# A change to a kernel

A Trainium2 kernel in Tile. Each change is traced through the code before it is run; then its result is given, and at the end why.

## The inputs

From the reference program:

~~~python
D_MODEL = 2048
BATCH = 1
SEQ = 256
DEPTH = 1
CHUNK = 64
Q_BLOCK = 128
ROPE_THETA = 10000.0
NORM_EPS = 1e-6
N_HEADS = 16
N_KV_HEADS = 4
HEAD_DIM = 128
ATTN_WIDTH = N_HEADS * HEAD_DIM
KV_WIDTH = N_KV_HEADS * HEAD_DIM
TOPK_MAX = 256
N_IDX_HEADS = 16
IDX_DIM = 64
SSM_EXPAND = 2
SSM_WIDTH = SSM_EXPAND * D_MODEL
SSM_HEAD_DIM = 64
SSM_HEADS = SSM_WIDTH // SSM_HEAD_DIM
SSM_GROUPS = 8
SSM_STATE = 128
CONV_WIDTH = 4
CONV_CH = SSM_WIDTH + 2 * SSM_GROUPS * SSM_STATE
D_FF = -(-8 * D_MODEL // (3 * 256)) * 256
IN_SIZES = (ATTN_WIDTH, KV_WIDTH, KV_WIDTH, N_IDX_HEADS * IDX_DIM, IDX_DIM, N_IDX_HEADS, SSM_WIDTH, CONV_CH, SSM_HEADS)
IN_COLS = sum(IN_SIZES)
kernel_name = 'hybrid_dsa_ssd_block'
_drawn_inputs = setup_inputs
def setup_inputs(seed: int = 0) -> dict:
    key = jax.random.key(seed)
    ks = jax.random.split(key, 20)
    f32 = jnp.float32
    L = DEPTH
    def nrm(k, shape, fan_in):
        return jax.random.normal(k, shape, f32) * (fan_in ** -0.5)
    def gain(k, shape):
        return 1.0 + 0.02 * jax.random.normal(k, shape, f32)
    dt0 = jnp.exp(jax.random.uniform(ks[8], (L, SSM_HEADS), f32, minval=math.log(1e-3), maxval=math.log(1e-1)))
    return {
        'x': jax.random.normal(ks[0], (BATCH, SEQ, D_MODEL), f32),
        'w_in': nrm(ks[1], (L, D_MODEL, IN_COLS), D_MODEL),
        'w_gate': nrm(ks[2], (L, D_MODEL, 2 * D_MODEL), D_MODEL),
        'w_attn_branch': nrm(ks[3], (L, ATTN_WIDTH, D_MODEL), ATTN_WIDTH),
        'w_ssm_branch': nrm(ks[4], (L, SSM_WIDTH, D_MODEL), SSM_WIDTH),
        'w_out': nrm(ks[5], (L, D_MODEL, D_MODEL), D_MODEL),
        'conv_w': nrm(ks[6], (L, CONV_WIDTH, CONV_CH), CONV_WIDTH),
        'conv_b': 0.02 * jax.random.normal(ks[7], (L, CONV_CH), f32),
        'dt_bias': dt0 + jnp.log(-jnp.expm1(-dt0)),
        'a_log': jnp.log(jax.random.uniform(ks[9], (L, SSM_HEADS), f32, minval=1.0, maxval=16.0)),
        'd_skip': 1.0 + 0.1 * jax.random.normal(ks[10], (L, SSM_HEADS), f32),
        'g_ssm_norm': gain(ks[11], (L, SSM_WIDTH)),
        'g_mix': gain(ks[12], (L, D_MODEL)),
        'g_ffn': gain(ks[13], (L, D_MODEL)),
        'w_ffn_in': nrm(ks[14], (L, D_MODEL, 2 * D_FF), D_MODEL),
        'w_ffn_out': nrm(ks[15], (L, D_FF, D_MODEL), D_FF),
        'g_final': gain(ks[16], (D_MODEL,)),
    }
def setup_inputs(seed=0):
    import zlib
    import numpy as np
    out = dict(_drawn_inputs(seed))
    spreads = {}
    factors = {'conv_b': 3.793, 'g_ssm_norm': 5.338, 'g_ffn': 4.174, 'g_final': 2.904}
    for name, (base, spread) in spreads.items():
        noise = np.random.default_rng([zlib.crc32(name.encode()), seed]).standard_normal(out[name].shape)
        drawn = base * np.exp(spread * noise) if base else spread * noise
        out[name] = __import__('jax').numpy.asarray(drawn.astype(out[name].dtype))
    for name, factor in factors.items():
        out[name] = (out[name] * factor).astype(out[name].dtype)
    return out
~~~

## The kernel

This version passes the check below. Parts that the changes do not touch are left out, as marked.

~~~python
import math
from contextlib import ExitStack, nullcontext
import concourse.bass as bass
import concourse.tile as tile
from concourse import mybir
from concourse._compat import with_exitstack
F32 = mybir.dt.float32
F32R = mybir.dt.float32r
AF = mybir.ActivationFunctionType
ALU = mybir.AluOpType
AX = mybir.AxisListType
P = 128
S = 256
T = S // P
D = 2048
KT = D // P
HD = 128
# ... lines 18 to 23 left out
GROUPS = 8
SH = 64
HPG = SH // GROUPS
# ... lines 27 to 33 left out
QUADS = (1, 1, 1, 0)
C_GM = 0
# ... lines 36 to 41 left out
K_ID = 0
# ... lines 43 to 52 left out
def hybrid_block(ctx, tc, xt, x, consts, cols, heads, gfin, w_a, w_i, w_m, w_g, w_ab, w_sb, w_o, w_f1, w_f2, out):
    nc = tc.nc
    cp = ctx.enter_context(tc.tile_pool(name="cp", bufs=1))
    wraw = ctx.enter_context(tc.tile_pool(name="wraw", bufs=3))
    whi = ctx.enter_context(tc.tile_pool(name="whi", bufs=4))
    wlo = ctx.enter_context(tc.tile_pool(name="wlo", bufs=4))
    big = ctx.enter_context(tc.tile_pool(name="big", bufs=11))
    mid = ctx.enter_context(tc.tile_pool(name="mid", bufs=8))
    ev = ctx.enter_context(tc.tile_pool(name="ev", bufs=2))
    sm = ctx.enter_context(tc.tile_pool(name="sm", bufs=2))
# ... lines 63 to 71 stand in the diff
        uid[0] += 1
        return f"{s}_{uid[0]}"
    def big_t(shape, dt=F32, name="b"):
        return big.tile(shape, dt, tag="s8", name=nm(name))
    def mid_t(shape, dt=F32, name="m"):
        return mid.tile(shape, dt, tag="s4", name=nm(name))
    def ev_t(shape, name):
        return ev.tile(shape, F32, tag="ev", name=nm(name))
    def tr_t(shape, name="tr"):
        return trp.tile(shape, F32, tag="tr", name=nm(name))
    def sd_t(shape, name="sd"):
        return trp.tile(shape, F32, tag="tr", name=nm(name))
# ... lines 84 to 89 left out
    def job_of(steps):
        job = [0, steps]
        jobs.append(job)
        advance(job)
        return job
    def tick(n):
        for job in list(jobs):
            job[0] -= n
            while job[0] <= 0 and job in jobs:
                advance(job)
    def finish(job):
        while job in jobs:
            advance(job)
    PRE = 3000
    hi_ops = []
    xt_sb = [big_t([P, 8, S], name="xt") for _ in range(2)]
# ... lines 106 to 112 left out
    ident = kc[:, K_ID : K_ID + P]
# ... lines 114 to 117 left out
    def ccol(base, i):
        return colp[:, base + i : base + i + 1]
# ... lines 120 to 135 left out
    xtra = []
    turn = [0]
    def hl_tiles():
        turn[0] += 1
        if xtra and turn[0] % 5 == 0:
            return xtra[0].tile([P, 1024], F32R, tag="hi", name=nm("hi")), xtra[0].tile([P, 1024], F32R, tag="lo", name=nm("lo"))
        return whi.tile([P, 1024], F32R, tag="hi", name=nm("hi")), wlo.tile([P, 1024], F32R, tag="lo", name=nm("lo"))
    def gemm(w, first, widths, nk, lhs, before=None, late=0):
        W, two = sum(widths), len(widths) == 2
        per = 1 if two else 2
        cuts = [(sum(widths[:i]), n) for i, n in enumerate(widths)]
        ps = [[], []]
# ... lines 148 to 150 left out
                ps[t] = [mm.tile([P, 512], F32, tag="mm", name=nm("mm"))[:, :n] for n in widths]
# ... lines 152 to 164 left out
                raw = wraw.tile([P, 4, 512], F32, tag="raw", name=nm("raw"))
# ... lines 166 to 204 left out
    def split(dst_hi, dst_lo, src, g=None):
        if g is None:
            nc.scalar.activation(dst_hi, src, AF.Copy)
            nc.vector.tensor_tensor(dst_lo, src, dst_hi.bitcast(F32), ALU.subtract)
        else:
            nc.scalar.activation(dst_hi, src, AF.Copy, scale=g)
            nc.vector.scalar_tensor_tensor(dst_lo, src, g, dst_hi.bitcast(F32), ALU.mult, ALU.subtract)
    def trans_split(src, dst_hi, dst_lo):
        for h in range(2):
            tp = tr_t([P, 2, S])
            for c in range(2):
                for t in range(T):
                    o = (2 * h + c) * P
                    nc.tensor.transpose(tp[:, c, t * P : (t + 1) * P], src(t, o), ident)
# ... lines 219 to 226 stand in the diff
        else:
            ks = (4 * c, 4 * c + 4)
        with tc.high_priority(PRE):
            load_xt(*ks)
# ... lines 231 to 238 stand in the diff
            return hi[i][:, j, t * P : (t + 1) * P], lo[i][:, j, t * P : (t + 1) * P]
        return f
    def lhs_quads(tiles):
        def f(k, t):
# ... lines 243 to 249 stand in the diff
        warm = sd_t([P, 512], name="warm")
        nc.tensor.matmul(warm, wz[:, :P], wz, start=True, stop=True)
    ps_a = gemm(w_a, 0, (400,), KT, lhs_u, u_chunk)[0]
    with tc.issue_after(hi_ops[-1].ins):
# ... lines 254 to 260 left out
    def rs(t):
        return rstd[:, t : t + 1]
    rope = smx.tile([P, 384], F32, tag="rope", bufs=1, name="rope")
    def rope_apply(dst, src, t, nh, half):
        cb, sb = (0, 128) if half == 64 else (256, 320)
        ct = rope[:, cb + t * half : cb + (t + 1) * half].unsqueeze(1)
        st = rope[:, sb + t * half : sb + (t + 1) * half].unsqueeze(1)
        tmp = smx.tile([P, 512], F32, tag="rtmp", name=nm("rtmp"))
        n = nh * 2 * half
        tv = tmp[:, :n].rearrange("p (h two d) -> p h two d", two=2, d=half)
        sv = src.rearrange("p (h two d) -> p h two d", two=2, d=half)
        dv = dst.rearrange("p (h two d) -> p h two d", two=2, d=half)
        sb_ = st.broadcast_to([P, nh, half])
        nc.vector.tensor_tensor(
            dst.rearrange("p (a d) -> p a d", d=half), src.rearrange("p (a d) -> p a d", d=half),
            ct.broadcast_to([P, 2 * nh, half]), ALU.mult,
        )
        nc.vector.tensor_tensor(tv[:, :, 0, :], sv[:, :, 1, :], sb_, ALU.mult)
        nc.vector.tensor_tensor(tv[:, :, 1, :], sv[:, :, 0, :], sb_, ALU.mult)
        nc.vector.tensor_tensor(dv[:, :, 0, :], dv[:, :, 0, :], tv[:, :, 0, :], ALU.subtract)
        nc.vector.tensor_tensor(dv[:, :, 1, :], dv[:, :, 1, :], tv[:, :, 1, :], ALU.add)
    widx = smx.tile([P, T, NIDX], F32, tag="widx", bufs=1, name="widx")
    dcols = cp.tile([P, 5, SH], F32, name="dcols")
# ... lines 284 to 289 left out
    def index_pairs(tok, npair, h0):
        for pr in range(npair):
# ... lines 292 to 301 stand in the diff
                tt = slice(t * P, (t + 1) * P)
# ... lines 303 to 324 stand in the diff
        for t in range(T):
            for i in range(2):
                nc.tensor.matmul(sqp[:, t : t + 1], part[:, i, t * P : (t + 1) * P], onec, start=(i == 0), stop=(i == 1))
        with tc.high_priority(PRE):
# ... lines 329 to 338 left out
        dl, e1, rest = wk0[:SH, 384:640], wk0[:SH, 640:896], wk0[:SH, 896:1024]
        r1, r2, ones, ea = wk1[:SH, 0:256], wk1[:SH, 256:512], wk1[:SH, 512:640], wk1[:SH, 640:641]
# ... lines 341 to 348 left out
        tp = tr_t([P, S])
# ... lines 350 to 353 left out
        nc.scalar.activation(e1, e1, AF.Exp, scale=-1.0)
# ... lines 355 to 363 left out
        nc.vector.tensor_scalar(e1, e1, 2.0, None, ALU.mult)
        nc.vector.scalar_tensor_tensor(r1, dl, 0.0, e1, ALU.max, ALU.add)
        nc.vector.tensor_scalar(r2, r1, ea, -1.0, ALU.mult, ALU.mult)
        nc.vector.memset(ones, 1.0)
# ... lines 368 to 373 stand in the diff
        tp = tr_t([P, S])
        for t in range(T):
            nc.tensor.transpose(tp[:, t * P : (t + 1) * P], kdup[:, t, :], ident)
        nc.vector.tensor_copy(kbd[0:64, 0, :], tp[0:64, :])
        nc.vector.tensor_copy(kbd[64:128, 1, :], tp[64:128, :])
        split(kbd_h, kbd_l, kbd)
        yield 24
# ... lines 381 to 401 stand in the diff
                nc.scalar.activation(a, tp[:, c, :], AF.Identity, scale=ccol(C_CW, 3 * 48 + ch), bias=ccol(C_CB, ch))
                for j in (2, 1, 0):
                    d = 3 - j
                    nc.vector.scalar_tensor_tensor(
# ... lines 406 to 445 stand in the diff
        nc.tensor.matmul(cps[:, 0:S], bT[:, g, 0:P], cT[:, g, :], start=True, stop=True)
        nc.tensor.matmul(cps[:, S:384], bT[:, g, P:S], cT[:, g, P:S], start=True, stop=True)
        cbm = smx.tile([P, 384], F32, tag="cbm", name=nm("cbm"))
        nc.vector.tensor_tensor(cbm[:, 0:P], cps[:, 0:P], tri, ALU.mult)
# ... lines 450 to 460 stand in the diff
            acum_d[g * HPG : (g + 1) * HPG, :].rearrange("h s -> (h s)").partition_broadcast(P),
        )
        yield 6
        cbm = ssm_scores(g)
# ... lines 465 to 471 stand in the diff
            tp = tr_t([P, 512])
            for c in range(4):
                nc.tensor.transpose(tp[:, c * P : (c + 1) * P], xs[:, c, t * P : (t + 1) * P], ident)
            nc.vector.tensor_tensor(
# ... lines 476 to 493 stand in the diff
                    for c in range(2):
                        hh = 2 * m + c
                        h = 4 * q + hh
# ... lines 497 to 500 left out
            for m in range(2):
                k = 2 * q + m
# ... lines 503 to 509 stand in the diff
            tp = tr_t([P, 2, S])
# ... lines 511 to 527 stand in the diff
            nc.tensor.matmul(sqp[:, t : t + 1], part[:, t * P : (t + 1) * P], onec, start=True, stop=True)
        sq = sm.tile([P, T], F32, tag="ssq", name=nm("ssq"))
        nc.vector.tensor_copy(sq, sqp)
        res.extend((rstd_of(sq, 512, "rsg"), yh, yl))
    def ssm_out(g, job, res):
        finish(job)
        r, yh, yl = res
        for nb in range(0, 4, 2):
            ps = gemm(w_sb, 4 * g + nb, (512, 512), 4, lambda k, t: (yh[:, k, t * P : (t + 1) * P], yl[:, k, t * P : (t + 1) * P]))
            for t in range(T):
                for n in range(2):
                    a = acc[t][:, (nb + n) * 512 : (nb + n + 1) * 512]
                    if g == 0:
                        nc.scalar.activation(a, ps[n][t], AF.Copy, scale=r[:, t : t + 1])
                    else:
# ... lines 543 to 551 stand in the diff
    finish(index)
    def heads_T(tok, dst):
        for h in range(2):
            tp = tr_t([P, 2, S])
            for c in range(2):
                for t in range(T):
                    o = (2 * h + c) * P
                    nc.tensor.transpose(tp[:, c, t * P : (t + 1) * P], tok[:, t, o : o + P], ident)
            nc.scalar.activation(dst[:, 2 * h : 2 * h + 2, :], tp, AF.Copy)
# ... lines 561 to 592 stand in the diff
                    nc.tensor.matmul(
                        lg[:, c, :n], qT[:, 2 * hp + c, t * P : (t + 1) * P], kTt[:, j, :n], start=True, stop=True
                    )
                nc.vector.scalar_tensor_tensor(
# ... lines 597 to 602 stand in the diff
            for h in range(4):
                nc.scalar.activation(
                    sc[:, h, :n], sc[:, h, :n], AF.Exp, bias=mx[:, h : h + 1], accum_out=den[:, h : h + 1]
                )
            nc.vector.reciprocal(den, den)
# ... lines 608 to 647 stand in the diff
        m = [big_t([P, 2, 4, S], F32R, name="mT") for _ in range(2)]
        mT.extend(m)
        for t in range(T):
# ... lines 651 to 658 stand in the diff
            yield 12
    for nb in range(0, 4, 2):
        made.append(job_of(merge_steps(nb, gemm(w_ab, 4 * nb, (512, 512), KT, lhs_ya))))
    def quad_steps(q, ops):
        f = big_t([P, 16, P], name="opf")
        for h in range(2):
            tp = tr_t([P, 2, S])
# ... lines 666 to 676 left out
        sub = lambda o, a, b: nc.vector.tensor_tensor(o, a, b, ALU.subtract)
        pairs = f[:, 0:8, :].rearrange("p (k t) n -> p k t n", t=T)
# ... lines 679 to 692 left out
        def get(i):
            if i < 8:
                return a[:, 0, i, :], a[:, 1, i, :]
            if i < 12:
# ... lines 697 to 731 stand in the diff
        return lhs_all(k, t)
    h_sb = [big_t([P, D], name="h") for _ in range(T)]
# ... lines 734 to 736 left out
    def out_steps(nb, ps, xr, behind, wait):
# ... lines 738 to 743 left out
        yield wait
# ... lines 745 to 747 left out
    for nb in range(0, 4, 2):
# ... lines 749 to 752 left out
        ps = gemm(w_o, 4 * nb, (512, 512), KT, lhs_m)
        if nb == 2:
            ahead = fetch(w_f1, 0, QUADS[0])
        quads_made = job_of(out_steps(nb, ps, xr, ahead["last"] if nb == 2 else None, 24 if nb == 2 else 36))
# ... lines 757 to 762 left out
    nc.vector.tensor_copy(rstd2, rstd_of(ssq2, D, "rs0"))
    def op_of(q, i):
# ... lines 765 to 828 stand in the diff
        for h in range(2):
            yield waits[h]
            tp = tr_t([P, 2, S])
# ... lines 832 to 848 left out
        def get(i):
            if i < 8:
                return a[:, 0, i, :], a[:, 1, i, :]
            j = {8: 0, 9: 1, 12: 2}[i]
            for (eh, el), o, n in ext:
                if o <= j < o + n:
                    return eh[:, j - o, :], el[:, j - o, :]
        made.append(get)
    def pair(p, seven, ext, waits):
        ps = block7(w_f1, 8 * p, QUADS, op_of, ahead if p == 0 else None)
        xa, xb = ev_t([P, T, 512], "xa"), ev_t([P, T, 512], "xb")
        x1, x2, x3, x4 = xa[:, 0, :], xa[:, 1, :], xb[:, 0, :], xb[:, 1, :]
        r0, r1 = rstd2[:, 0:1], rstd2[:, 1:2]
        add = lambda o, i, b: nc.vector.tensor_tensor(o, ps[i], b, ALU.add)
# ... lines 863 to 876 left out
        return job_of(act_steps(lambda t, o: (x2, x3)[t][:, o : o + P], seven, ext, waits, made)), made
    def act_of(act, i):
        job, made = act
# ... lines 880 to 904 left out
    first = 0
    for p0, p1, quads in PAIR_GROUPS:
# ... lines 907 to 930 left out
        for nb in (0, 2, 3):
# ... lines 932 to 948 left out
        for nb in range(4):
# ... lines 950 to 955 left out
def _layout(inp):
# ... lines 957 to 959 left out
    def pack(w, cols, k0=0, k1=None):
# ... lines 961 to 966 left out
    wg, wab, wsb, wo = f("w_gate")[0], f("w_attn_branch")[0], f("w_ssm_branch")[0], f("w_out")[0]
# ... lines 968 to 975 left out
    for dim, cb, sb in ((HD, K_CA, K_SA), (IDX, K_CI, K_SI)):
        inv = np.float32(10000.0) ** (-np.arange(0, dim, 2, dtype=np.float32) / np.float32(dim))
        ang = tok[:, None] * inv[None, :].astype(np.float32)
        for base, tab in ((cb, np.cos(ang)), (sb, np.sin(ang))):
            cst[:, base : base + dim] = tab.reshape(T, P, dim // 2).transpose(1, 0, 2).reshape(P, dim)
    qpos = np.arange(P)
    for t, base in ((0, K_V0), (1, K_V1)):
# ... lines 983 to 992 left out
    def pack2(n0, n1):
        b = np.concatenate([n0, n1], axis=1)
        n = b.shape[1]
# ... lines 996 to 1001 stand in the diff
    u_cols = lambda s: w_in[:, s : s + 512]
    pairs = [(u_cols(12368), u_cols(12880)), (u_cols(13392), u_cols(13904))]
# ... lines 1004 to 1021 stand in the diff
        pack7(wf2[512 * p0 : 512 * p1, b : b + 512], wf2[512 * p0 : 512 * p1, b + 512 : b + 1024], quads)
        for p0, p1, quads in PAIR_GROUPS if quads is not None for b in range(0, D, 1024)
    ] + [pack2(*(wf2[512 * PAIR_GROUPS[-1][0] :, s : s + 512] for s in (0, 512)))]
      + [pack(wf2, (s, s + 512), 512 * PAIR_GROUPS[-1][0], DFF) for s in (1024, 1536)])
    return a
def kernel(**inputs):
    import numpy as _np
    import concourse.bacc as _bacc
# ... lines 1030 to 1036 stand in the diff
        args.append(nc.dram_tensor(f"in_{name}_dram", a.shape, _mybir.dt.from_np(a.dtype), kind="ExternalInput").ap())
    args.append(nc.dram_tensor("out_0_dram", (S, D), _mybir.dt.float32, kind="ExternalOutput").ap())
    with _tile.TileContext(nc, schedule_with_timeline_sim=True) as tc:
# ... lines 1040 to 1042 left out
~~~

## The check

Each version is built for the chip and then run in the instruction-level simulator with its race detector on. The run must end, and the outputs must be finite and agree with the reference within bounds. A version can fail by a data race, a semaphore race, a deadlock, NaN or inf, wrong values, a read of memory that it has not written, or a refusal by the build. The simulator fills memory that was never written with NaN and refuses most reads of bytes that still belong to an earlier tile. Tile gives a tile its slot at its first write; tiles of one tag take their slots in the order in which the code first writes them, while other ready work may be reordered; a deadlock over slots is found when the kernel is built.

## Change 1, to the kernel above

~~~diff
--- before.py
+++ after.py
@@ -63,9 +63,9 @@
     smx_ctx = ctx.enter_context(ExitStack())
     smx = smx_ctx.enter_context(tc.tile_pool(name="smx", bufs=2))
     dp = ctx.enter_context(tc.tile_pool(name="dp", bufs=1, space=bass.MemoryType.DRAM))
-    pctx = ctx.enter_context(ExitStack())
-    mm = pctx.enter_context(tc.tile_pool(name="mm", bufs=6, space=bass.MemoryType.PSUM))
-    trp = pctx.enter_context(tc.tile_pool(name="trp", bufs=2, space=bass.MemoryType.PSUM))
+    uop = smx_ctx.enter_context(tc.tile_pool(name="uop", bufs=1))
+    mm = ctx.enter_context(tc.tile_pool(name="mm", bufs=7, space=bass.MemoryType.PSUM, reuse_waits="tile"))
+    trp = ctx.enter_context(tc.tile_pool(name="trp", bufs=1, space=bass.MemoryType.PSUM, reuse_waits="tile"))
     ctx.enter_context(tc.manual_schedule(engines={mybir.EngineType.PE}))
     uid = [0]
     def nm(s):
@@ -219,8 +219,9 @@
             split(dst_hi[:, 2 * h : 2 * h + 2, :], dst_lo[:, 2 * h : 2 * h + 2, :], tp)
             if h == 0:
                 yield 18
-    u_hi = [big_t([P, 8, S], F32R, name="uh") for _ in range(2)]
-    u_lo = [big_t([P, 8, S], F32R, name="ul") for _ in range(2)]
+    ua = [big_t([P, 2, 8, P], F32R, name="ua") for _ in range(4)]
+    def xt_of(k):
+        return xt_sb[k // 8][:, k % 8, :]
     def u_chunk(c, part=0):
         if c == 0:
             ks = (0, 2) if part == 0 else (2, 4)
@@ -231,8 +232,12 @@
             if c == 0 and part == 0:
                 nc.scalar.dma_start(colp[:, C_GM : C_GM + KT], cols[:, C_GM : C_GM + KT])
             for k in range(*ks):
-                i, j = divmod(k, 8)
-                split(u_hi[i][:, j, :], u_lo[i][:, j, :], xt_sb[i][:, j, :], ccol(C_GM, k))
+                q, j = divmod(k, 4)
+                hi, lo = (ua[q][:, i, 2 * j : 2 * j + 2, :].rearrange("p t n -> p (t n)") for i in range(2))
+                split(hi, lo, xt_of(k), ccol(C_GM, k))
+    def lhs_u(k, t):
+        q, j = divmod(k, 4)
+        return ua[q][:, 0, 2 * j + t, :], ua[q][:, 1, 2 * j + t, :]
     def lhs_of(hi, lo):
         def f(k, t):
             i, j = divmod(k, 8)
@@ -243,7 +248,6 @@
             a = tiles[k // 4]
             return a[:, 0, k % 4, t * P : (t + 1) * P], a[:, 1, k % 4, t * P : (t + 1) * P]
         return f
-    lhs_u = lhs_of(u_hi, u_lo)
     wz = cp.tile([P, 512], mybir.dt.bfloat16, name="wz")
     nc.vector.memset(wz, 0.0)
     for i in range(9):
@@ -292,10 +296,10 @@
             tq = tr_t([P, S])
             for t in range(T):
                 nc.tensor.transpose(tq[:, t * P : (t + 1) * P], tok[:, t, pr * P : (pr + 1) * P], ident)
-            qh = smx.tile([P, S], F32R, tag="qih", name=nm("qih"))
-            ql = smx.tile([P, S], F32R, tag="qil", name=nm("qil"))
+            tmp = mid_t([P, 2, S], F32R, name="qtmp")
+            qh, ql = tmp[:, 0, :], tmp[:, 1, :]
             split(qh, ql, tq)
-            yield 12
+            yield 10
             for t in range(T):
                 n = P * (t + 1)
                 dots = sd_t([P, 2, S])
@@ -303,22 +307,24 @@
                 nc.tensor.matmul(dots[:, :, :n], qh[:, tt], kbd_h[:, :, :n], start=True, stop=False)
                 nc.tensor.matmul(dots[:, :, :n], qh[:, tt], kbd_l[:, :, :n], start=False, stop=False)
                 nc.tensor.matmul(dots[:, :, :n], ql[:, tt], kbd_h[:, :, :n], start=False, stop=True)
-                rl = smx.tile([P, 2, S], F32, tag="relu", name=nm("relu"))
+                rl = smx.tile([P, 2, S], F32, tag="rtmp", name=nm("relu"))
                 nc.scalar.activation(rl[:, :, :n], dots[:, :, :n], AF.Relu)
                 for hh in range(2):
                     h = h0 + 2 * pr + hh
                     prev = isc[t] if seen[t] else inits[t]
                     nc.vector.scalar_tensor_tensor(isc[t], rl[:, hh, :n], widx[:, t, h : h + 1], prev, ALU.mult, ALU.add)
                     seen[t] = True
-                yield 12
+                yield 10
     def head_steps():
         xsq = [big_t([P, 8, S], name="xsq") for _ in range(2)]
-        part = smx.tile([P, 2, S], F32, tag="relu", name="part")
+        part = smx.tile([P, 2, S], F32, tag="rtmp", name="part")
         yield 30
         for i in range(2):
             with tc.issue_after(hi_ops[-1].ins):
                 nc.scalar.activation(xsq[i], xt_sb[i], AF.Square)
-            nc.vector.tensor_reduce(part[:, i, :], xsq[i].rearrange("p k s -> p s k"), AX.X, ALU.add)
+            for n in (4, 2):
+                nc.vector.tensor_tensor(xsq[i][:, :n, :], xsq[i][:, :n, :], xsq[i][:, n : 2 * n, :], ALU.add)
+            nc.vector.tensor_tensor(part[:, i, :], xsq[i][:, 0, :], xsq[i][:, 1, :], ALU.add)
             yield 12
         yield 30
         sqp = sd_t([P, T])
@@ -368,6 +374,7 @@
         for t in range(T):
             nc.vector.tensor_tensor_scan(dl[:, t * P : (t + 1) * P], ones, r2[:, t * P : (t + 1) * P], 0.0, ALU.mult, ALU.add)
         nc.vector.tensor_scalar(rest, dl[:, 0:P], -1.0, dl[:, P - 1 : P], ALU.mult, ALU.add)
+        nc.vector.tensor_scalar(r2, dl, -1.0, None, ALU.mult)
         nc.gpsimd.dma_start(acum_d, dl)
         kbd = mid_t([P, 2, S], name="kbd")
         nc.gpsimd.memset(kbd, 0.0)
@@ -381,21 +388,20 @@
         yield from index_pairs(qi_a, 2, 12)
         yield 48
         tp = tr_t([P, 5, SH])
-        for i, src in enumerate((r1[:, 0:P], r1[:, P:S], dl[:, 0:P], dl[:, P:S], rest)):
+        for i, src in enumerate((r1[:, 0:P], r1[:, P:S], r2[:, 0:P], r2[:, P:S], rest)):
             nc.tensor.transpose(tp[:, i, :], src, ident[:SH, :SH])
         nc.vector.tensor_copy(dcols, tp)
-    def conv_take(ps):
-        xk = ev_t([P, T, 512], "xk")
-        for t in range(T):
-            nc.scalar.activation(xk[:, t, :], ps[t], AF.Copy, scale=rs(t))
-        return xk
+    def scaled(v):
+        for t in range(T):
+            nc.scalar.activation(v[t], v[t], AF.Copy, scale=rs(t))
+        return v
     def conv_steps(xk, cb, dst):
         for h in range(2):
             tp = tr_t([P, 2, S])
             for c in range(2):
                 for t in range(T):
                     o = (2 * h + c) * P
-                    nc.tensor.transpose(tp[:, c, t * P : (t + 1) * P], xk[:, t, o : o + P], ident)
+                    nc.tensor.transpose(tp[:, c, t * P : (t + 1) * P], xk[t][:, o : o + P], ident)
             for c in range(2):
                 ch = cb * 4 + 2 * h + c
                 a = dst[:, 2 * h + c, :]
@@ -406,40 +412,183 @@
                         a[:, d:], tp[:, c, : S - d], ccol(C_CW, j * 48 + ch), a[:, d:], ALU.mult, ALU.add
                     )
             if h == 0:
-                yield 12
+                yield 24
         nc.scalar.activation(dst, dst, AF.Silu)
-    def convs(ps, cb, dst):
-        xk = [conv_take(p) for p in ps]
-        yield 18
-        for i in range(2):
-            yield from conv_steps(xk[i], cb + i, dst[:, 4 * i : 4 * i + 4, :])
+    def convs(v, cb, dst):
+        for n in range(2):
+            scaled(v[n])
+        yield 24
+        for n in range(2):
+            yield from conv_steps(v[n], cb + n, dst[:, 4 * n : 4 * n + 4, :])
             yield 24
+    def halves(raw, cuts):
+        out = {}
+        for i, n in cuts:
+            hi, lo = (v[:, : n * 512] for v in hl_tiles())
+            src = raw[:, i : i + n, :].rearrange("p k n -> p (k n)")
+            hi_ops.append(nc.scalar.activation(hi, src, AF.Copy))
+            nc.vector.tensor_tensor(lo, src, hi.bitcast(F32), ALU.subtract)
+            for j in range(n):
+                out[i + j] = hi[:, j * 512 : (j + 1) * 512], lo[:, j * 512 : (j + 1) * 512]
+        return out
+    nts = [0]
+    def fetch(w, i, seven):
+        with tc.high_priority(PRE):
+            raw = wraw.tile([P, 4, 512], F32, tag="raw", name=nm("raw"))
+            nc.sync.dma_start(raw.rearrange("p k n -> p (k n)"), w[i])
+            if not seven:
+                return halves(raw, ((0, 2), (2, 2)))
+            b = halves(raw, ((0, 2),))
+            nts[0] += 1
+            ta = mid_t([P, 2, 512], name="ta")
+            tb = xtra[0].tile([P, 2, 512], F32, tag="tb", name=nm("tb")) if xtra and nts[0] % 2 else mid_t([P, 2, 512], name="tb")
+            nc.vector.tensor_tensor(ta, raw[:, 2:4, :], raw[:, 1:3, :], ALU.subtract)
+            nc.vector.tensor_tensor(tb[:, 0, :], raw[:, 3, :], ta[:, 0, :], ALU.subtract)
+            b["last"] = nc.vector.tensor_tensor(tb[:, 1, :], raw[:, 0, :], tb[:, 0, :], ALU.subtract)
+            for base, t in ((6, tb), (4, ta)):
+                for j, v in halves(t, ((0, 2),)).items():
+                    b[base + j] = v
+            b.update(halves(raw, ((3, 1),)))
+            return b
+    def block7(w, first, quads, get, ahead=None, after=None, order=None):
+        n7 = sum(quads)
+        n1 = 4 * len(quads) - 2 * n7
+        left = {i: 3 * n7 for i in (1, 6, 7)}
+        left.update({i: 3 * (n7 + n1) for i in (2, 3, 4, 5)})
+        if after is not None:
+            left[5], left[8] = 3 * n7, 3 * n1
+        ps = {}
+        def prods(a, *uses):
+            ah, al = a
+            begun = set()
+            for i, b in uses:
+                if i not in ps:
+                    if i == 8:
+                        finish(after)
+                    ps[i] = tr_t([P, 512], "p8") if i == 8 else mm.tile([P, 512], F32, tag="mm", name=nm(f"p{i}"))
+                    begun.add(i)
+            for x, part in ((ah, 0), (ah, 1), (al, 0)):
+                for i, b in uses:
+                    left[i] -= 1
+                    nc.tensor.matmul(ps[i], x, b[part], start=i in begun, stop=left[i] == 0)
+                    begun.discard(i)
+            tick(3 * len(uses))
+        if order is None:
+            order = [(q, part) for q in range(len(quads)) for part in range(2)]
+            if after is not None:
+                order[1:3] = order[2:0:-1]
+        for q, part in order:
+            seven = quads[q] and part == 0
+            if q == part == 0 and ahead is not None:
+                b = ahead
+            else:
+                b = fetch(w, first + 2 * q + part, seven)
+            if seven:
+                prods(get(q, 0), (1, b[1]))
+                prods(get(q, 2), (2, b[0]))
+                prods(get(q, 9), (6, b[6]))
+                prods(get(q, 3), (4, b[7]))
+                prods(get(q, 1), (7, b[5]))
+                prods(get(q, 8), (5, b[4]))
+                prods(get(q, 12), (3, b[3]))
+                continue
+            k0 = 4 if quads[q] else 4 * part
+            d0 = 10 if quads[q] else 8 + 2 * part
+            for k in range(2):
+                a1, a2 = get(q, k0 + 2 * k), get(q, k0 + 2 * k + 1)
+                b0, b1 = b[2 * k], b[2 * k + 1]
+                if after is not None:
+                    prods(a1, (2, b0), (3, b1))
+                    prods(a2, (4, b0), (8, b1))
+                else:
+                    prods(a1, (2, b0))
+                    prods(a2, (4, b0), (5, b1))
+                    prods(get(q, d0 + k), (3, b1))
+        return ps
+    def merged(ps, alloc=ev_t):
+        xa, xb = alloc([P, T, 512], name="xa"), alloc([P, T, 512], name="xb")
+        x1, x2, x3, x4 = xa[:, 0, :], xa[:, 1, :], xb[:, 0, :], xb[:, 1, :]
+        add = lambda o, i, b: nc.vector.tensor_tensor(o, ps[i], b, ALU.add)
+        with tc.high_priority(2 * PRE):
+            nc.scalar.activation(x1, ps[1], AF.Copy)
+            add(x2, 6, x1)
+            add(x3, 7, x2)
+            add(x1, 2, x1)
+            add(x4, 4, x3)
+            add(x2, 5, x2)
+            add(x3, 5, x3)
+            add(x2, 3, x2)
+        return (x1, x4), (x2, x3)
+    us = uop.tile([P, 3, 2, 3, P], F32R, name="us")
+    ud = uop.tile([P, 2, 10, P], F32R, name="ud")
+    swaps = []
+    def operand_steps():
+        yield 60
+        for q in (3, 0, 1, 2):
+            f = big_t([P, 16, P], name="uf")
+            for k in range(4):
+                o = f[:, 2 * k : 2 * k + 2, :].rearrange("p t n -> p (t n)")
+                nc.scalar.activation(o, xt_of(4 * q + k), AF.Copy, scale=ccol(C_GM, 4 * q + k))
+            pairs = f[:, 0:8, :].rearrange("p (k t) n -> p k t n", t=T)
+            sub = lambda o, a, b: nc.vector.tensor_tensor(o, a, b, ALU.subtract)
+            if QUADS[q]:
+                nc.vector.tensor_tensor(f[:, 8, :], f[:, 1, :], f[:, 3, :], ALU.add)
+                sub(f[:, 9, :], f[:, 8, :], f[:, 0, :])
+                sub(f[:, 10, :], f[:, 2, :], f[:, 9, :])
+                sub(f[:, 11:13, :], pairs[:, 2:4, 0, :], pairs[:, 2:4, 1, :])
+                sub(f[:, 13, :], f[:, 0, :], f[:, 1, :])
+                split(us[:, q, 0], us[:, q, 1], f[:, 8:11, :])
+                split(ud[:, 0, 4 + 2 * q : 6 + 2 * q, :], ud[:, 1, 4 + 2 * q : 6 + 2 * q, :], f[:, 11:13, :])
+                swaps.append((ua[q], f[:, 13, :]))
+            else:
+                sub(f[:, 8:12, :], pairs[:, :, 0, :], pairs[:, :, 1, :])
+                split(ud[:, 0, 0:4, :], ud[:, 1, 0:4, :], f[:, 8:12, :])
+            yield 24
+    def op_u(q, i):
+        if i < 8:
+            return ua[q][:, 0, i, :], ua[q][:, 1, i, :]
+        if i in (8, 9, 12) and QUADS[q]:
+            j = {8: 0, 9: 1, 12: 2}[i]
+            return us[:, q, 0, j, :], us[:, q, 1, j, :]
+        j = 2 * q + i - 6 if QUADS[q] else i - 8
+        return ud[:, 0, j, :], ud[:, 1, j, :]
     head = job_of(head_steps())
-    bT = big_t([P, 8, S], name="bT")
-    cT = big_t([P, 8, S], name="cT")
+    operands = job_of(operand_steps())
+    ORDER = ((3, 0), (3, 1), (0, 0), (0, 1), (1, 0), (1, 1), (2, 0), (2, 1))
     mblk = 0
-    def pair_u():
+    def pair_u(w=None):
         nonlocal mblk
-        mblk += 1
-        return gemm(w_m, 8 * (mblk - 1), (512, 512), KT, lhs_u)
-    job_of(convs(pair_u(), 8, bT))
-    job_of(convs(pair_u(), 10, cT))
-    finish(head)
+        if w is None:
+            mblk += 1
+            return block7(w_m, 8 * (mblk - 1), QUADS, op_u, order=ORDER)
+        return block7(w_g, w, QUADS, op_u, order=ORDER)
     def index_steps(ps):
-        qi = [ev_t([P, T, 384], "qi") for _ in range(2)]
+        qi = big_t([P, 2, T, 384], name="qi")
         for b in range(2):
             for t in range(T):
-                rope_apply(qi[b][:, t, :], ps[b][t], t, 6, 32)
+                rope_apply(qi[:, b, t, :], ps[b][t], t, 6, 32)
         yield 36
         for b in range(2):
-            yield from index_pairs(qi[b], 3, 6 * b)
+            yield from index_pairs(qi[:, b], 3, 6 * b)
         for t in range(T):
             for r in range(TOPK // 8):
                 m8 = sm.tile([P, 8], F32, tag="m8", name=nm("m8"))
                 nc.vector.max(m8, isc[t])
                 nc.vector.match_replace(isc[t], m8, isc[t], NEG_SEL)
             nc.vector.tensor_scalar(isc[t], isc[t], -3.2e38, NEG_BIAS, ALU.is_gt, ALU.mult)
-    index = job_of(index_steps(gemm(w_i, 0, (384, 384), KT, lhs_u)))
+    ps_i = gemm(w_i, 0, (384, 384), KT, lhs_u)
+    finish(operands)
+    index = job_of(index_steps(ps_i))
+    for a, f in swaps:
+        split(a[:, 0, 1, :], a[:, 1, 1, :], f)
+    bT = big_t([P, 8, S], name="bT")
+    cT = big_t([P, 8, S], name="cT")
+    v = pair_u()
+    finish(head)
+    conv_b = job_of(convs(merged(v), 8, bT))
+    v = pair_u()
+    finish(conv_b)
+    conv_c = job_of(convs(merged(v), 10, cT))
     acc = [big_t([P, D], name="acc") for _ in range(T)]
     def ssm_scores(g):
         cps = tr_t([P, 384])
@@ -450,11 +599,10 @@
         nc.scalar.activation(cbm[:, P:S], cps[:, P:S], AF.Copy)
         nc.vector.tensor_tensor(cbm[:, S:384], cps[:, S:384], tri, ALU.mult)
         return cbm
-    def ssm_steps(g, psx, psz, res):
-        xk = conv_take(psx)
-        z = ev_t([P, T, 512], "z")
-        for t in range(T):
-            nc.scalar.activation(z[:, t, :], psz[t], AF.Silu, scale=rs(t))
+    def ssm_steps(g, xk, z, res):
+        scaled(xk)
+        for t in range(T):
+            nc.scalar.activation(z[t], z[t], AF.Silu, scale=rs(t))
         abc = big_t([P, HPG, S], name="abc")
         nc.gpsimd.dma_start(
             abc.rearrange("p h s -> p (h s)"),
@@ -465,7 +613,7 @@
         yield 12
         xs = mid_t([P, 4, S], name="xsc")
         yield from conv_steps(xk, g, xs)
-        yield 72
+        yield 40
         xdt = mid_t([P, T, 512], name="xdt")
         hs = slice(g * HPG, (g + 1) * HPG)
         for t in range(T):
@@ -476,18 +624,22 @@
                 xdt[:, t, :].rearrange("p (h d) -> p h d", d=64), tp.rearrange("p (h d) -> p h d", d=64),
                 dcols[:, t, hs].unsqueeze(2).broadcast_to([P, HPG, 64]), ALU.mult,
             )
+            if t == 0:
+                yield 14
         for q in range(2):
             E = big_t([P, 4, 384], name="E")
             for hh in range(4):
                 av = abc[:, 4 * q + hh, :]
-                for lo, ao, i, op in ((0, 0, 2, ALU.subtract), (P, P, 4, ALU.add), (S, P, 3, ALU.subtract)):
-                    h = g * HPG + 4 * q + hh
+                h = g * HPG + 4 * q + hh
+                for lo, ao, i in ((0, 0, 2), (S, P, 3)):
                     nc.vector.tensor_scalar(
-                        E[:, hh, lo : lo + P], av[:, ao : ao + P], dcols[:, i, h : h + 1], 0.0, op, ALU.min
+                        E[:, hh, lo : lo + P], av[:, ao : ao + P], dcols[:, i, h : h + 1], 0.0, ALU.add, ALU.min
                     )
-            nc.scalar.activation(E, E, AF.Exp)
+                nc.scalar.activation(E[:, hh, P:S], av[:, P:S], AF.Exp, bias=dcols[:, 4, h : h + 1])
+            diag = E.rearrange("p h (b n) -> p h b n", b=3)[:, :, 0::2, :]
+            nc.scalar.activation(diag, diag, AF.Exp)
             nc.vector.tensor_tensor(E, E, cbm.unsqueeze(1).broadcast_to([P, 4, 384]), ALU.mult)
-            yield 36 - 6 * q
+            yield 30 - 10 * q
             yp = sd_t([P, 2, S], name="yp")
             for m in range(2):
                 for k, lo, n in ((0, 0, S), (1, S, P)):
@@ -503,7 +655,7 @@
                 nc.vector.scalar_tensor_tensor(
                     xs[:, k, :], xs[:, k, :], ccol(C_DS, 4 * g + k), yp[:, m, :], ALU.mult, ALU.add
                 )
-        yield 30
+        yield 18
         yh = mid_t([P, 4, S], F32R, name="yh")
         yl = mid_t([P, 4, S], F32R, name="yl")
         for h in range(2):
@@ -511,17 +663,18 @@
             for c in range(2):
                 for t in range(T):
                     o = (2 * h + c) * P
-                    nc.tensor.transpose(tp[:, c, t * P : (t + 1) * P], z[:, t, o : o + P], ident)
+                    nc.tensor.transpose(tp[:, c, t * P : (t + 1) * P], z[t][:, o : o + P], ident)
             v = xs[:, 2 * h : 2 * h + 2, :]
             nc.vector.tensor_tensor(v, v, tp, ALU.mult)
             for c in range(2):
                 k = 2 * h + c
                 split(yh[:, k, :], yl[:, k, :], xs[:, k, :], ccol(C_GS, 4 * g + k))
             if h == 0:
-                yield 12
+                yield 16
         nc.scalar.activation(xs, xs, AF.Square)
+        nc.vector.tensor_tensor(xs[:, 0:2, :], xs[:, 0:2, :], xs[:, 2:4, :], ALU.add)
         part = smx.tile([P, 512], F32, tag="rtmp", name=nm("ysq"))[:, :S]
-        nc.vector.tensor_reduce(part, xs.rearrange("p k s -> p s k"), AX.X, ALU.add)
+        nc.vector.tensor_tensor(part, xs[:, 0, :], xs[:, 1, :], ALU.add)
         yield 40
         sqp = sd_t([P, T], name="sqp")
         for t in range(T):
@@ -543,9 +696,10 @@
                         nc.vector.scalar_tensor_tensor(a, ps[n][t], r[:, t : t + 1], a, ALU.mult, ALU.add)
     pend = None
     for g in range(GROUPS):
-        ps = pair_u()
+        v = pair_u()
+        finish(conv_c if pend is None else pend[1])
         res = []
-        job = job_of(ssm_steps(g, *ps, res))
+        job = job_of(ssm_steps(g, *merged(v), res))
         if pend is not None:
             ssm_out(*pend)
         pend = (g, job, res)
@@ -561,32 +715,35 @@
             yield 9
     vh = big_t([P, 2, T, 512], F32R, name="vh")
     kTt = mid_t([P, 4, S], name="kT")
-    def key_steps(psk, psv):
-        kt_ = ev_t([P, T, 512], "ktok")
-        for t in range(T):
-            rope_apply(kt_[:, t, :], psk[t], t, 4, 64)
-            split(vh[:, 0, t, :], vh[:, 1, t, :], psv[t], rs(t))
+    def key_steps(k, v):
+        kt_ = mid_t([P, T, 512], name="ktok")
+        for t in range(T):
+            rope_apply(kt_[:, t, :], k[t], t, 4, 64)
+            split(vh[:, 0, t, :], vh[:, 1, t, :], v[t], rs(t))
         yield 48
         yield from heads_T(kt_, kTt)
-    keys = job_of(key_steps(*pair_u()))
+    v = pair_u()
+    finish(pend[1])
+    keys = job_of(key_steps(*merged(v)))
     ssm_out(*pend)
     finish(keys)
     ya_hi = [big_t([P, 8, S], F32R, name="yah") for _ in range(2)]
     ya_lo = [big_t([P, 8, S], F32R, name="yal") for _ in range(2)]
-    def attn_steps(j, psq, psg):
-        qt = ev_t([P, T, 512], "qtok")
-        sg = ev_t([P, T, 512], "sg")
-        for t in range(T):
-            rope_apply(qt[:, t, :], psq[t], t, 4, 64)
-            nc.scalar.activation(sg[:, t, :], psg[t], AF.Sigmoid, scale=rs(t))
+    def attn_steps(j, q, sg):
+        qt = mid_t([P, T, 512], name="qtok")
+        for t in range(T):
+            rope_apply(qt[:, t, :], q[t], t, 4, 64)
+            nc.scalar.activation(sg[t], sg[t], AF.Sigmoid, scale=rs(t))
             a = acc[t][:, j * 512 : (j + 1) * 512]
-            nc.vector.tensor_tensor(a, a, sg[:, t, :], ALU.mult)
-        yield 36
+            nc.vector.tensor_tensor(a, a, sg[t], ALU.mult)
+        yield 30
         qT = mid_t([P, 4, S], name="qT")
         yield from heads_T(qt, qT)
+        scs = []
         for t in range(T):
             n = P * (t + 1)
             sc = mid_t([P, 4, S], name="sc")
+            scs.append(sc)
             for hp in range(2):
                 lg = sd_t([P, 2, S], name="lg")
                 for c in range(2):
@@ -597,6 +754,7 @@
                     sc[:, 2 * hp : 2 * hp + 2, :n], lg[:, :, :n], HD ** -0.5,
                     isc[t].unsqueeze(1).broadcast_to([P, 2, n]), ALU.mult, ALU.add,
                 )
+                yield 10
             mx = sm.tile([P, 4], F32, tag="mx", name=nm("mx"))
             nc.vector.tensor_reduce(mx, sc[:, :, :n], AX.X, ALU.max, negate=True)
             den = sm.tile([P, 4], F32, tag="den", name=nm("den"))
@@ -608,40 +766,44 @@
             nc.vector.tensor_tensor(
                 sc[:, :, :n], sc[:, :, :n], den.unsqueeze(2).broadcast_to([P, 4, n]), ALU.mult
             )
-            yield 42
-            av = sd_t([P, 4, P], name="av")
-            avf = av.rearrange("p h q -> p (h q)")
+        yield 18
+        for t in range(T):
+            pTs = []
             for s in range(t + 1):
                 tp = tr_t([P, 512])
                 for h in range(4):
-                    nc.tensor.transpose(tp[:, h * P : (h + 1) * P], sc[:, h, s * P : (s + 1) * P], ident)
+                    nc.tensor.transpose(tp[:, h * P : (h + 1) * P], scs[t][:, h, s * P : (s + 1) * P], ident)
                 pT = mid_t([P, 2, 512], F32R, name="pT")
                 split(pT[:, 0, :], pT[:, 1, :], tp)
-                yield 18
-                jd = slice(j * HD, (j + 1) * HD)
+                pTs.append(pT)
+                yield 12
+            av = sd_t([P, 4, P], name="av")
+            avf = av.rearrange("p h q -> p (h q)")
+            jd = slice(j * HD, (j + 1) * HD)
+            for s, pT in enumerate(pTs):
                 nc.tensor.matmul(avf, vh[:, 0, s, jd], pT[:, 0, :], start=(s == 0), stop=False)
                 nc.tensor.matmul(avf, vh[:, 0, s, jd], pT[:, 1, :], start=False, stop=False)
                 nc.tensor.matmul(avf, vh[:, 1, s, jd], pT[:, 0, :], start=False, stop=(s == t))
             i, o = divmod(4 * j, 8)
             split(ya_hi[i][:, o : o + 4, t * P : (t + 1) * P], ya_lo[i][:, o : o + 4, t * P : (t + 1) * P], av)
-            yield 6
+            yield 12
     attn = None
     for j in range(NKV):
-        ps = pair_u()
+        v = pair_u()
         if attn is not None:
             finish(attn)
-        attn = job_of(attn_steps(j, *ps))
+        attn = job_of(attn_steps(j, *merged(v)))
+    sga = []
+    for nb in range(0, 4, 2):
+        v = pair_u(4 * nb)
+        if nb == 2:
+            finish(attn)
+        for v in merged(v, ev_t if nb == 0 else mid_t):
+            for t in range(T):
+                nc.scalar.activation(v[t], v[t], AF.Sigmoid, scale=rs(t))
+            sga.append(v)
     smx_ctx.close()
     xtra.append(ctx.enter_context(tc.tile_pool(name="xtra", bufs=1, reuse_waits="tile")))
-    sga = []
-    for nb in range(0, 4, 2):
-        ps = gemm(w_g, 4 * nb, (512, 512), KT, lhs_u)
-        for n in range(2):
-            sg = mid_t([P, T, 512], name="sga")
-            for t in range(T):
-                nc.scalar.activation(sg[:, t, :], ps[n][t], AF.Sigmoid, scale=rs(t))
-            sga.append(sg)
-    finish(attn)
     lhs_ya = lhs_of(ya_hi, ya_lo)
     mT, made = [], []
     def merge_steps(nb, ps):
@@ -651,8 +813,8 @@
             for n in range(2):
                 sg = sga[nb + n]
                 a = acc[t][:, (nb + n) * 512 : (nb + n + 1) * 512]
-                nc.vector.tensor_tensor(sg[:, t, :], ps[n][t], sg[:, t, :], ALU.mult)
-                nc.vector.tensor_tensor(a, a, sg[:, t, :], ALU.add)
+                nc.vector.tensor_tensor(sg[t], ps[n][t], sg[t], ALU.mult)
+                nc.vector.tensor_tensor(a, a, sg[t], ALU.add)
         yield 36
         for n in range(2):
             yield from trans_split(lambda t, c: acc[t][:, (nb + n) * 512 + c : (nb + n) * 512 + c + P], m[n][:, 0], m[n][:, 1])
@@ -697,35 +859,6 @@
                 return b[:, 0, i - 8, :], b[:, 1, i - 8, :]
             return ext[:, q, 0, :], ext[:, q, 1, :]
         ops.append(get)
-    def halves(raw, cuts):
-        out = {}
-        for i, n in cuts:
-            hi, lo = (v[:, : n * 512] for v in hl_tiles())
-            src = raw[:, i : i + n, :].rearrange("p k n -> p (k n)")
-            nc.scalar.activation(hi, src, AF.Copy)
-            nc.vector.tensor_tensor(lo, src, hi.bitcast(F32), ALU.subtract)
-            for j in range(n):
-                out[i + j] = hi[:, j * 512 : (j + 1) * 512], lo[:, j * 512 : (j + 1) * 512]
-        return out
-    nts = [0]
-    def fetch(w, i, seven):
-        with tc.high_priority(PRE):
-            raw = wraw.tile([P, 4, 512], F32, tag="raw", name=nm("raw"))
-            nc.sync.dma_start(raw.rearrange("p k n -> p (k n)"), w[i])
-            if not seven:
-                return halves(raw, ((0, 2), (2, 2)))
-            b = halves(raw, ((0, 2),))
-            nts[0] += 1
-            ta = mid_t([P, 2, 512], name="ta")
-            tb = mid_t([P, 2, 512], name="tb") if nts[0] % 2 else xtra[0].tile([P, 2, 512], F32, tag="tb", name=nm("tb"))
-            nc.vector.tensor_tensor(ta, raw[:, 2:4, :], raw[:, 1:3, :], ALU.subtract)
-            nc.vector.tensor_tensor(tb[:, 0, :], raw[:, 3, :], ta[:, 0, :], ALU.subtract)
-            b["last"] = nc.vector.tensor_tensor(tb[:, 1, :], raw[:, 0, :], tb[:, 0, :], ALU.subtract)
-            for base, t in ((6, tb), (4, ta)):
-                for j, v in halves(t, ((0, 2),)).items():
-                    b[base + j] = v
-            b.update(halves(raw, ((3, 1),)))
-            return b
     lhs_all = lhs_quads(mT)
     def lhs_m(k, t):
         finish(made[k // 8])
@@ -765,64 +898,7 @@
         if len(ops) <= q:
             finish(quads_made)
         return ops[q](i)
-    pctx.close()
-    mm = ctx.enter_context(tc.tile_pool(name="mmf", bufs=7, space=bass.MemoryType.PSUM, reuse_waits="tile"))
-    trp = ctx.enter_context(tc.tile_pool(name="trf", bufs=1, space=bass.MemoryType.PSUM, reuse_waits="tile"))
     sq5 = sm.tile([P, T, 5], F32, tag="sq5", bufs=1, name="sq5")
-    def block7(w, first, quads, get, ahead=None, after=None):
-        n7 = sum(quads)
-        n1 = 4 * len(quads) - 2 * n7
-        left = {i: 3 * n7 for i in (1, 6, 7)}
-        left.update({i: 3 * (n7 + n1) for i in (2, 3, 4, 5)})
-        if after is not None:
-            left[5], left[8] = 3 * n7, 3 * n1
-        ps = {}
-        def prods(a, *uses):
-            ah, al = a
-            begun = set()
-            for i, b in uses:
-                if i not in ps:
-                    if i == 8:
-                        finish(after)
-                    ps[i] = tr_t([P, 512], "p8") if i == 8 else mm.tile([P, 512], F32, tag="mm", name=nm(f"p{i}"))
-                    begun.add(i)
-            for x, part in ((ah, 0), (ah, 1), (al, 0)):
-                for i, b in uses:
-                    left[i] -= 1
-                    nc.tensor.matmul(ps[i], x, b[part], start=i in begun, stop=left[i] == 0)
-                    begun.discard(i)
-            tick(3 * len(uses))
-        order = [(q, part) for q in range(len(quads)) for part in range(2)]
-        if after is not None:
-            order[1:3] = order[2:0:-1]
-        for q, part in order:
-            seven = quads[q] and part == 0
-            if q == part == 0 and ahead is not None:
-                b = ahead
-            else:
-                b = fetch(w, first + 2 * q + part, seven)
-            if seven:
-                prods(get(q, 0), (1, b[1]))
-                prods(get(q, 2), (2, b[0]))
-                prods(get(q, 9), (6, b[6]))
-                prods(get(q, 3), (4, b[7]))
-                prods(get(q, 1), (7, b[5]))
-                prods(get(q, 8), (5, b[4]))
-                prods(get(q, 12), (3, b[3]))
-                continue
-            k0 = 4 if quads[q] else 4 * part
-            d0 = 10 if quads[q] else 8 + 2 * part
-            for k in range(2):
-                a1, a2 = get(q, k0 + 2 * k), get(q, k0 + 2 * k + 1)
-                b0, b1 = b[2 * k], b[2 * k + 1]
-                if after is not None:
-                    prods(a1, (2, b0), (3, b1))
-                    prods(a2, (4, b0), (8, b1))
-                else:
-                    prods(a1, (2, b0))
-                    prods(a2, (4, b0), (5, b1))
-                    prods(get(q, d0 + k), (3, b1))
-        return ps
     def act_steps(src, seven, ext, waits, made):
         a = big_t([P, 2, 8, P], F32R, name="act")
         f = xtra[0].tile([P, 7, P], F32, tag="f", name=nm("actf")) if seven else None
@@ -996,6 +1072,13 @@
         return b.reshape(-1, 2, 128, n).transpose(0, 2, 1, 3).reshape(-1, 128, 2 * n)
     def blocks(w, k0=0, k1=None):
         return np.concatenate([pack2(w[k0:k1, s : s + 512], w[k0:k1, s + 512 : s + 1024]) for s in range(0, D, 1024)])
+    def pack7(n0, n1, quads):
+        t = []
+        for q, seven in enumerate(quads):
+            r = [(n0[k * 128 : (k + 1) * 128], n1[k * 128 : (k + 1) * 128]) for k in range(4 * q, 4 * q + 4)]
+            t.append(np.concatenate([r[1][0], r[0][0], r[0][1], r[1][1]] if seven else [*r[0], *r[1]], axis=1))
+            t.append(np.concatenate([*r[2], *r[3]], axis=1))
+        return np.stack(t)
     wa = np.concatenate([w_in[:, 3840:4176], w_in[:, 14416:14480]], axis=1)
     a["w_a"] = np.ascontiguousarray(pack(wa, (0, 400)))
     a["w_i"] = pack2(w_in[:, 3072:3456], w_in[:, 3456:3840])
@@ -1004,18 +1087,11 @@
     pairs += [(u_cols(8272 + 512 * g), u_cols(4176 + 512 * g)) for g in range(GROUPS)]
     pairs += [(u_cols(2048), u_cols(2560))]
     pairs += [(u_cols(512 * j), wg[:, 2048 + 512 * j : 2560 + 512 * j]) for j in range(NKV)]
-    a["w_m"] = np.concatenate([pack2(*p) for p in pairs])
-    a["w_g"] = blocks(wg[:, :D])
+    a["w_m"] = np.concatenate([pack7(*p, QUADS) for p in pairs])
+    a["w_g"] = np.concatenate([pack7(wg[:, b : b + 512], wg[:, b + 512 : b + 1024], QUADS) for b in range(0, D, 1024)])
     a["w_ab"] = blocks(wab)
     a["w_sb"] = np.concatenate([blocks(wsb, 512 * g, 512 * (g + 1)) for g in range(GROUPS)])
     a["w_o"] = blocks(wo)
-    def pack7(n0, n1, quads):
-        t = []
-        for q, seven in enumerate(quads):
-            r = [(n0[k * 128 : (k + 1) * 128], n1[k * 128 : (k + 1) * 128]) for k in range(4 * q, 4 * q + 4)]
-            t.append(np.concatenate([r[1][0], r[0][0], r[0][1], r[1][1]] if seven else [*r[0], *r[1]], axis=1))
-            t.append(np.concatenate([*r[2], *r[3]], axis=1))
-        return np.stack(t)
     a["w_f1"] = np.concatenate([
         pack7(wf1[:, 512 * p : 512 * (p + 1)], wf1[:, DFF + 512 * p : DFF + 512 * (p + 1)], QUADS) for p in range(NPAIR)])
     a["w_f2"] = np.concatenate([
@@ -1030,7 +1106,7 @@
     import concourse.tile as _tile
     from concourse import mybir as _mybir
     from concourse.bass_utils import run_bass_kernel_spmd as _run
-    nc = _bacc.Bacc("TRN2", target_bir_lowering=False, num_devices=1)
+    nc = _bacc.Bacc("TRN2", target_bir_lowering=False, num_devices=1, dynamic_dma_scratch_size=4096)
     arrays, args = {}, []
     for name, a in _layout(inputs).items():
         arrays[f"in_{name}_dram"] = a
~~~

### Trace

Step 1. The hunks, in order.
- Pools: `uop` (bufs=1) is added inside `smx_ctx`. PSUM `mm` goes from 6 to 7 and `trp` from 2 to 1, both for the whole kernel.
- `u_hi/u_lo` become four `ua` tiles [P,2,8,P], tag s8. `lhs_u` is rewritten.
- `index_pairs`: qh/ql move into one s4 tile; relu and `part` move to tag rtmp.
- `head_steps`: the reduces become add trees; r2 becomes -dl and feeds dcols rows 2 and 3.
- conv takes scaled SBUF views. `halves`, `fetch` and `block7` move up; `merged`, `operand_steps` and `op_u` are new.
- `pair_u` runs seven-product blocks. qi moves from ev to s8. `finish(head)` moves after the first block.
- ssm: the E block exponent changes, waits change, the square sum becomes a tree. Attention is split into a logits phase and an output phase.
- The w_g blocks run before `smx_ctx.close()`. The old pool switch is removed.
- `_layout` packs w_m and w_g with `pack7`; DMA scratch becomes 4096.

Step 2. PSUM: 7 + 1 one-bank tiles make 8 banks of 2 KiB. Does any step hold two tr tiles? conv, heads_T, trans_split and logits each read tp or lg before their yield. Old attention held `av` while tp was written, which one slot could not serve. Now pTs are built first, and `av` is taken after the last `tp`, with no yield between its matmuls. yp, cps, tq and dots are also read before their yields. The warm tiles have no reader. One slot suffices on the printed lines.

Step 3. mm banks. `ps_a` takes 2 and w_i takes 4: 6 of 7. The first block7 begins with q=3, a plain quad, and takes p2, p4, p5, p3; then (0,0) adds p1, p6, p7. Are the old banks released without later PE work? ps_i is read by `rope_apply`, emitted by `job_of` before the block. Where the head reads ps_a is partly left out, but its printed yields up to `sqp` sum to 30+12+12+30=84 ticks. ssm_out's gemm takes 4 banks, after `merged` has emitted its evacuations. No cycle.

Step 4. Does index read kbd_h before the head writes it, now that `finish(head)` is later? w_i has 16·2·2·3 = 192 matmuls. The head's kbd split stands behind 84 printed ticks, and index waits 36 more after w_i, so near 228. The gemm's tick line and some head lines are left out; the printed numbers leave a margin of 144. Rope is read at 192, and its writer should lie around 84. dcols and rstd are needed only by `scaled` and ssm, both behind `finish(head)`.

Step 5. Algebra. Per quad f0=A11, f1=A21, f2=A12, f3=A22. f8=A21+A22=S1, f9=S1-A11=S2, f10=A12-S2=S4, f13=A11-A21=S3. raw is [B21,B11,B12,B22]; ta=[B12-B11, B22-B12]; tb0=B22-ta0=T2; tb1=B21-T2. The products are p1=A11·B11, p2=A12·B21, p6=S2·T2, p4=A22·(B21-T2), p7=S3·(B22-B12), p5=S1·(B12-B11), p3=S4·B22. `merged`: x1=p1+p2=C11, x2=p1+p6, x3=x2+p7, x4=x3+p4=C21, x2+p5+p3=C12, x3+p5=C22. The return `(x1, x4), (x2, x3)` is n0 and n1 by t. Plain parts: p5 gets a2·b1 and p3 gets (a1-a2)·b1, so C12 and C22 are right.

Step 6. Indices. ud: q=3 uses i-8, so 0..3. q=0,1,2 with i=10,11 use 2q+i-6, so 4..9, the slices written as 4+2q:6+2q. us: 8→0, 9→1, 12→2 match f[8:11]. get(q,1) must be S3: the swap writes ua[q] slot 1 after `gemm(w_i...)`, so w_i reads A21 and every block7 reads S3. `left`: n7=3, n1=10; p2 gets 3+10 products of three matmuls, matching stop. Each `begun` start hits the first matmul of a tile alone in its bank; by the Trainium skill's page on PSUM that clears the bank's bits, and no other group shares it.

Step 7. s8 slots, 11. xt 2 + ua 4 + xsq 2 + uf3, uf0, uf1 = 11; uf2 waits for uf3 or xsq, which only ACT and DVE work releases. At qi: ua 4, uf 3 and qi, with xt draining. ssm: ua 4, bT, cT, acc 2, abc = 9, E = 10. The second E makes 11; the first E's matmuls into yp are emitted before it. Exact, but not cyclic. Attention: ua 4, acc 2, vh 1, ya 4 = 11; qi is gone by `finish(index)`. mT comes after ua and vh are done.

Step 8. s4 slots, 8. Attention at a fetch: kTt, qT, two sc, plus ta and tb = 6; with pT tiles up to about 7. ssm: old yh and yl, xs, xdt, ta, tb = 6. In the head phase wk0, wk1 and kbd_h allocations are left out, so that sum cannot be formed. ev, 2 slots: every `merged` follows a finish of the previous holder. w_g's first pair takes ev after attention j=3 has consumed q and sg in its first step; the second takes mid.

Step 9. hl slots: a seven fetch makes 4 hi and 4 lo; `whi` and `wlo` have 4 each, and its prods follow without another fetch. `fetch` tests `xtra` before indexing it. Seven fetches before `ahead`: 17 blocks × 3 = 51, so number 52 is even and takes mid, as the first did before.

Step 10. rtmp, 2 slots of 2 KiB. `part` lives from about tick 42 to 84, before index's ropes at 192. ysq is held across `yield 40`. No second long holder is printed.

Step 11. SBUF. us 3·2·3·128·4 = 9216, ud 2·10·128·4 = 10240, together 19456. Removed: qih and qil 4096, relu 4096, scratch 16384-4096 = 12288, together 20480, taking the carveout of 16 KiB. Net -1024 bytes. The gpsimd DMAs left move at most 128 long rows, few descriptors; the Trainium skill's DMA page gives 16 B a descriptor, so a smaller ring holds them.

Step 12. Decay. r2 is rewritten after both scans read it; Tile tracks that. E diagonal = min(av - acum, 0), same as before. The middle block drops the min: av ≤ 0 within its tile and rest = last - dl ≤ 0, so exp stays ≤ 1. `0::2` takes blocks 0 and 2; block 1 is written by its own Exp, so all 384 columns are written before the multiply.

Step 13. Trees: xsq 8→4→2→1 and xs 4→2→1 add every row, in place at equal offsets. `merged` gives each DVE add one PSUM input, which that engine allows. `smx_ctx.close()` follows `finish(attn)` and the last `op_u` reader.

Step 14. w_g: `pair_u(0)` and `pair_u(8)`; pack7 gives 8 tiles per block, and `w is None` treats 0 properly. w_m 8·(mblk-1) fits as well.

Step 15. No printed fault is found. The riskiest access is index reading kbd_h without `finish(head)`, closed by `yield 36` behind w_i's 192 ticks; next is the s8 pool at exactly 11. The unseen mid allocations leave some chance of a slot deadlock. The forecast is a pass.

Verdict before the run: it passes the check (chance of passing: 82 in 100).

### Result

The version passed the check.

## Why change 1 passed

A near version produced NaN or inf:

~~~text
NonfiniteError: dt.float32@abc_388_2104_set+1536:[[2048, 128], [1, 128]]_acted has 103 nonfinite elements, 0.628662109375%
~~~

From that version to this one:

~~~diff
--- before.py
+++ after.py
@@ -632,7 +632,12 @@
                 av = abc[:, 4 * q + hh, :]
                 h = g * HPG + 4 * q + hh
-                for lo, ao, i in ((0, 0, 2), (P, P, 4), (S, P, 3)):
-                    nc.scalar.activation(E[:, hh, lo : lo + P], av[:, ao : ao + P], AF.Exp, bias=dcols[:, i, h : h + 1])
-            nc.vector.scalar_tensor_tensor(E, E, 1.0, cbm.unsqueeze(1).broadcast_to([P, 4, 384]), ALU.min, ALU.mult)
+                for lo, ao, i in ((0, 0, 2), (S, P, 3)):
+                    nc.vector.tensor_scalar(
+                        E[:, hh, lo : lo + P], av[:, ao : ao + P], dcols[:, i, h : h + 1], 0.0, ALU.add, ALU.min
+                    )
+                nc.scalar.activation(E[:, hh, P:S], av[:, P:S], AF.Exp, bias=dcols[:, 4, h : h + 1])
+            diag = E.rearrange("p h (b n) -> p h b n", b=3)[:, :, 0::2, :]
+            nc.scalar.activation(diag, diag, AF.Exp)
+            nc.vector.tensor_tensor(E, E, cbm.unsqueeze(1).broadcast_to([P, 4, 384]), ALU.mult)
             yield 30 - 10 * q
             yp = sd_t([P, 2, S], name="yp")
~~~

The place that most easily breaks is the decay exponential in `ssm_steps`. `r2` is now minus `dl`, so the two diagonal blocks form av + (-acum). On the causal side, which `cbm` keeps, this is at most 0; on the masked side it is positive and can be large. The line that keeps it finite is `dcols[:, i, h : h + 1], 0.0, ALU.add, ALU.min`, applied before `nc.scalar.activation(diag, diag, AF.Exp)`; the multiply by `cbm` comes afterwards.

The near version ran `AF.Exp` straight on `av` with that bias and clamped only afterwards, with `ALU.min` against 1.0. Its message names an activation result on an `abc` slice of [128, 128] with 103 nonfinite elements; 103/16384 is the printed 0.6287%. The row step of 2048 is the 8·256 elements of one `abc` row, so an offset of 1536 in the same unit is head 6 of the group at column 0: the first diagonal block, the only one that reads columns 0 to 127.

The off-diagonal block needs no clamp: `rest` is the last cumulative value minus each earlier one, and `av` is a running sum of non-positive terms, so both are at most 0. That clamp was dropped soundly.

The rule comes from the message and code: the check refuses a nonfinite activation result, even one that a later min would turn into 1. What the near version gives on a chip is not run.

The trace in hindsight. The forecast was right. Step 12 decided it: it found the diagonal still clamped before `AF.Exp` and the middle block's exponent non-positive. It did not ask what the masked half would reach without the clamp, and step 15 ranked `kbd_h` and the s8 pool as riskiest instead.

False: step 4, "needed only by `scaled` and ssm"; `rs(t)` is also read in `key_steps`, `attn_steps` and the w_g sigmoids, all later than `finish(head)`. Step 10, "from about tick 42"; `part` is first written after `yield 30`, so from about 30. Step 4, "near 228", is also a little off: the first `dots` that read `kbd_h` stand behind a further `yield 10` in `index_pairs`, so near 238, which only widens the margin.

Steps 3, 4 and 8 rested partly on left-out lines, and step 11 on an assumed 16 KiB default and a guess about ring needs. The pass settles, for the build and simulator, the slot counts, the fit and the `kbd_h` order.

To carry over. When a clamp around an exponential is moved or dropped, work out the exponent's sign over the masked half too, and check that the clamp stands before the exponential wherever it can be positive.
